# A change to a kernel

A Trainium2 kernel in Tile. Each change is traced through the code before it is run; then its result is given, and at the end why.

## The inputs

From the reference program:

~~~python
D_MODEL = 1024
BATCH = 1
SEQ = 256
DEPTH = 2
GRID_W = 64
CTX_LEN = 256
HEAD_DIM = 64
A_HEADS = 4
A_KV_HEADS = 2
A_BLOCK = 128
A_WINDOW = 128
ROPE_BASE = 10000.0
SSD_HEADS = 8
SSD_HEAD_DIM = 64
SSD_INNER = SSD_HEADS * SSD_HEAD_DIM
SSD_GROUPS = 2
SSD_STATE = 64
SSD_CONV = 5
SSD_CHUNK = 128
SSD_CONV_DIM = SSD_INNER + 2 * SSD_GROUPS * SSD_STATE
NA_HEADS = 4
NA_WIN_ROWS = 8
NA_WIN_COLS = 16
A_WIDTH = A_HEADS * HEAD_DIM
NA_WIDTH = NA_HEADS * HEAD_DIM
D_MIX = A_WIDTH + SSD_INNER + NA_WIDTH
A_IN = (A_HEADS + 2 * A_KV_HEADS) * HEAD_DIM
SSD_IN = SSD_INNER + SSD_CONV_DIM + 2 * SSD_HEADS
NA_IN = 3 * NA_WIDTH
N_IN = A_IN + SSD_IN + NA_IN
MOE_GROUPS = 4
MOE_EXPERTS = 8
MOE_TOPK = 2
D_EXPERT = 256
N_MOD = 6
RMS_EPS = 1e-6
NEG_INF = -1e30
kernel_name = 'hybrid_parallel_heads_diffusion_trunk'
F32 = jnp.float32
~~~

The reference program's inputs, by name, type and shape:

~~~text
x: float32 [1, 256, 1024]
c: float32 [1, 1024]
ctx: float32 [1, 256, 1024]
c_ctx: float32 [1024]
w_mod: float32 [2, 1024, 6144]
b_mod: float32 [2, 6144]
g_mix: float32 [2, 1024]
w_in: float32 [2, 1024, 2576]
attn_sink: float32 [2, 4]
ssd_conv_w: float32 [2, 5, 768]
ssd_conv_b: float32 [2, 768]
ssd_dt_bias: float32 [2, 2, 8]
ssd_a_log: float32 [2, 2, 8]
ssd_d: float32 [2, 8]
ssd_norm_g: float32 [2, 512]
na_rpb: float32 [2, 4, 15, 31]
w_out: float32 [2, 1024, 1024]
g_ffn: float32 [2, 1024]
w_router_group: float32 [2, 1024, 4]
b_router_group: float32 [2, 4]
w_router_expert: float32 [2, 1024, 32]
b_router_expert: float32 [2, 32]
w_exp_gate: float32 [2, 4, 8, 1024, 256]
w_exp_up: float32 [2, 4, 8, 1024, 256]
w_exp_down: float32 [2, 4, 8, 256, 1024]
g_final: float32 [1024]
~~~

## The kernel

This version passes the check below. Parts that the changes do not touch are left out, as marked.

~~~python
from contextlib import ExitStack
import concourse.bass as bass
import concourse.tile as tile
from concourse import mybir
from concourse._compat import with_exitstack
F32 = mybir.dt.float32
FR = mybir.dt.float32r
BF = mybir.dt.bfloat16
I32 = mybir.dt.int32
AF = mybir.ActivationFunctionType
ALU = mybir.AluOpType
AX = mybir.AxisListType
PSUM = bass.MemoryType.PSUM
DRAM = bass.MemoryType.DRAM
P = 128
D = 1024
KD = 8
# ... lines 18 to 33 left out
def backbone(ctx: ExitStack, tc, I, out, dbg=None):
    nc = tc.nc
    V, S, G, T = nc.vector, nc.scalar, nc.gpsimd, nc.tensor
    def dump(name, ap):
        if dbg is not None and name in dbg:
            nc.scalar.dma_start(dbg[name], ap)
    per = ctx.enter_context(tc.tile_pool(name="per", bufs=1))
    ring = ctx.enter_context(tc.tile_pool(name="ring", bufs=1))
    o1 = ctx.enter_context(tc.tile_pool(name="o1", bufs=1))
    psum = ctx.enter_context(tc.tile_pool(name="psum", bufs=1, space=PSUM))
    dram = ctx.enter_context(tc.tile_pool(name="dram", bufs=1, space=DRAM))
    BANKS = {"mm": 2, "sp": 2, "tp": 1, "ys": 1, "sd": 1, "mod": 1}
    def ps(tag, shape=(P, 512)):
        return psum.tile(list(shape), F32, tag=tag, name=tag, bufs=BANKS[tag])
    RING = {"w": 3, "x4": 4, "sp": 2, "xn": 1, "m": 1}
    NRING2 = (4, 5)
    def slot(tag, dtype=F32):
        return ring.tile([P, 2048], dtype, tag=tag, name=tag, bufs=RING[tag])
    def unit(src, tag="w", line=None):
        n = src.shape[-1]
        t = slot(tag)
# ... lines 55 to 58 left out
    def bcast_row(tile_, src, eng=nc.scalar):
        eng.dma_start(tile_, bass.AP(tensor=src.tensor, offset=src.offset, ap=[[0, P]] + list(src.ap)[-1:]))
    class Line:
        def __init__(self):
            self.last = None
        def __call__(self, i_):
            if self.last is not None:
                tc.add_manual_dep(i_.ins, self.last.ins.name,
                                  mybir.DependencyInfo(mybir.DependencyClass.NoSync, mybir.DependencyReason.DATA),
                                  reason="order on an engine")
            self.last = i_
# ... lines 70 to 72 left out
    x01 = [per.tile([P, 2, D], F32, name=f"x{i}") for i in range(2)]
# ... lines 74 to 86 left out
    modrow = dram.tile([2, 2, 4, D], F32, name="modrow")
    h2d = dram.tile([512, D], F32, name="h2d")
    MD = {}
    def mod_setup(pool, first):
# ... lines 91 to 102 left out
        else:
            start_pool(G.memset(cc, 0.0))
# ... lines 105 to 107 left out
        MD.update(cc=cc, bm=bm, pool=pool, m=slot("m"))
    mcols = {}
    def mod_gen(l, q):
# ... lines 111 to 124 left out
        msb = MD["pool"].tile([P, 512], F32, tag="msb", name="msb", bufs=1)
# ... lines 126 to 149 left out
    def rstd_of(pool, ss, n, cnt, line=None, dve_line=None):
# ... lines 151 to 155 left out
        i_ = G.tensor_tensor(rs, ms, nhalf[:, 0:cnt], op=ALU.pow)
# ... lines 157 to 159 left out
    def eight(n, dtype=F32):
        m = 2048 // n
        ts = [o1.tile([P, m, n], dtype, tag=tag, name=tag) for tag in (("oA", "oB") if m == 4 else ("oA",))]
        def at(k, cols=slice(0, n), n_=None):
            return ts[k // m][:, k % m if n_ is None else slice(k % m, k % m + n_), cols]
        return at
    ncopy = [0]
    def pcopy(dst, src):
        ncopy[0] += 1
        if ncopy[0] % 2:
            S.copy(dst, src)
        else:
            V.tensor_copy(dst, src)
    def squares(t, hv, bank="sp"):
        S.activation(ps(bank), X[t][:, hv * 512:(hv + 1) * 512], AF.Square, accum_out=ssx[:, t, hv:hv + 1])
    def split(w, n, eng=V):
        wh, wl = (a[:, :n] for a in slot("sp", FR).rearrange("p (a n) -> a p n", a=2))
        S.copy(wh, w)
        eng.tensor_tensor(wl, w, wh.bitcast(F32), op=ALU.subtract)
        return wh, wl
    def wunit(l, u):
        if (l, u) in pre:
            return pre.pop((l, u))
        return unit(I["win"][l, u], line=load_line if l else None)
    pre = {}
    def mixers(l):
# ... lines 186 to 188 left out
        with ExitStack() as es:
            big = es.enter_context(tc.tile_pool(name=f"abig{l}", bufs=1))
            tp = es.enter_context(tc.tile_pool(name=f"atmp{l}", bufs=1))
            sm = es.enter_context(tc.tile_pool(name=f"asm{l}", bufs=6))
            def s2(shape, name):
                return tp.tile([P] + shape, F32, tag="s2", name=name, bufs=6)
            def t4(shape, name, dtype=F32):
                return tp.tile([P] + shape, dtype, tag="t4", name=name, bufs=4)
            def t2(shape, name):
                return tp.tile([P] + shape, F32, tag="t2", name=name, bufs=5)
# ... lines 199 to 201 left out
            def fetch_slab(m):
                if m in (0, 4, 7):
                    t = big.tile([P, 6, NTK], F32, tag="xc", name="xc").rearrange("p k n -> p (k n)")[:, 0:2048]
                else:
                    t = MD["m"] if m in (2, 6) else slot("w" if m == 3 else "xn")
                nc.sync.dma_start(t, I["wmod"][0, 0, m])
                slabs.append(t)
            if l == 0:
                fetch_slab(0)
                pre[0, 0] = slot("w")
# ... lines 212 to 220 left out
            masks = big.tile([P, 4 * P], FR, name="masks")
# ... lines 222 to 232 left out
            def tables():
                i_ = nc.sync.dma_start(cw, I["convw"][l])
                if l:
                    load_line(i_)
# ... lines 237 to 256 left out
            xh_, xl_ = ([slot("x4", FR).rearrange("p (k n) -> p k n", k=4) for _ in range(2)] for _ in range(2))
# ... lines 258 to 261 left out
            def modulate(k, n, s, x_, eng=V):
                seg = slice(s * 256, (s + 1) * 256)
                start_dve(V.tensor_copy(xh(k, seg, n), x_))
                eng.tensor_tensor(xl(k, seg, n), x_, xh(k, seg, n).bitcast(F32), op=ALU.subtract)
            def transposed(k2, s, xn):
                p = ps(("sp", "sp", "ys", "sd", "tp", "mod", "ys", "sd")[2 * k2 + s], (P, 2, 256))
                for kk in range(2):
                    for i in range(2):
                        k = k2 * 2 + kk
                        T.transpose(p[:, kk, i * P:(i + 1) * P], xn[i][:, k * P:(k + 1) * P], ident)
# ... lines 272 to 294 left out
            def part(i):
                parts.append([a.rearrange("p (k m) -> p k m", k=2) for a in
                              split(w01[i // 2][:, (i % 2) * 1024:(i % 2 + 1) * 1024], 1024, G)])
            def main(k, tiles):
                wh, wl = (a[:, k % 2] for a in parts[k // 2])
                for c in tiles:
                    cs = slice(c * P, (c + 1) * P)
                    start_pe(T.matmul(acc[c], wh[:, cs], xh(k)[:, 0], start=(k == 0), stop=False))
                    start_pe(T.matmul(acc[c], wh[:, cs], xl(k)[:, 0], start=False, stop=False))
                    start_pe(T.matmul(acc[c], wl[:, cs], xh(k)[:, 0], start=False, stop=(k == KD - 1)))
            if l == 0:
                acc = [ps("mm"), ps("mm"), ps("sp"), ps("sp")]
# ... lines 307 to 314 left out
                for t in range(4):
                    for hv in range(2):
                        squares(t, hv, "sp")
                s1 = sm.tile([P, 4], F32, tag="ss", name="s1")
                V.tensor_tensor(s1, ssx[:, :, 0], ssx[:, :, 1], op=ALU.add)
                rs = rstd_of(sm, s1, D, 4)
# ... lines 321 to 334 left out
                def columns(m, t):
# ... lines 336 to 343 left out
                    for s in range(2):
                        seg = slice(s * 256, (s + 1) * 256)
                        b_ = bc[:, m, s:s + 1]
# ... lines 347 to 349 left out
                        if s:
                            start_dve(V.tensor_scalar_add(h_, xf(m, seg), b_))
                        else:
                            start_act(S.activation(h_, xf(m, seg), AF.Identity, bias=b_))
                    for s in range(2):
                        seg = slice(s * 256, (s + 1) * 256)
                        start_dve(V.scalar_tensor_tensor(xl(m, seg)[:, 0], xf(m, seg), bc[:, m, s:s + 1],
                                                         xh(m, seg)[:, 0].bitcast(F32), op0=ALU.add,
                                                         op1=ALU.subtract))
# ... lines 359 to 363 left out
                rsb = t4([NTK], "rsb")
# ... lines 365 to 382 left out
                pre.update({(0, u): wunit(0, u) for u in (3, 4)})
                tl = Tiles([(2, 0), (2, 1)])
            else:
                acc = []
                tl = Tiles((u, i) for u in range(3) for i in range(2))
                xn = eight(D // 2)
                xn = [xn(2 * t, n_=2).rearrange("p k n -> p (k n)") for t in range(4)]
                s1 = sm.tile([P, 4], F32, tag="ss", name="s1")
                V.tensor_tensor(s1, ssx[:, :, 0], ssx[:, :, 1], op=ALU.add)
                rs = rstd_of(sm, s1, D, 4, start_pool)
                mod_setup(tp, False)
                start_pool(G.tensor_copy(identb, ident))
                for t in range(4):
                    if t == 2:
                        S.activation(xn[t], X[t], AF.Copy, scale=rs[:, t:t + 1])
                    else:
                        V.tensor_scalar_mul(xn[t], X[t], rs[:, t:t + 1])
                ac, bc = mcols[l, 0, "a"], mcols[l, 0, "b"]
                for k2 in range(4):
                    for s in range(2):
                        p = transposed(k2, s, xn[2 * s:2 * s + 2])
# ... lines 404 to 412 left out
                        modulate(2 * k2, 2, s, x_, V if s else G)
# ... lines 414 to 437 left out
            for ct in range(6):
# ... lines 439 to 443 left out
                G.memset(xp[:, :, 0:2], 0.0)
                G.memset(xp[:, :, 258:260], 0.0)
                S.copy(xp[:, :ns, 2:258], pv)
                yh = s2([2, 256], "yh")
                S.activation(yh[:, :ns], pv, AF.Identity, bias=cb[:, ct:ct + 1], scale=cw[:, ct, 2:3])
                for k in (0, 1, 3, 4):
                    V.scalar_tensor_tensor(yh[:, :ns], xp[:, :ns, k:k + 256], cw[:, ct, k:k + 1], yh[:, :ns],
                                           op0=ALU.mult, op1=ALU.add)
                th = s2([2, 256], "th")
                S.activation(th[:, :ns], yh[:, :ns], AF.Tanh)
                V.scalar_tensor_tensor(xc[:, ct, :n].rearrange("p (s n) -> p s n", s=ns), th[:, :ns], 1.0,
                                       yh[:, :ns], op0=ALU.add, op1=ALU.mult)
# ... lines 456 to 461 left out
            outs = [ps(b) for b in (("tp", "ys", "sd", "sp") if l == 0 else ("mm", "mm", "sp", "sp"))]
            wN(wn, 400, outs)
            for t, p in enumerate(outs):
                V.tensor_tensor(u0[:, t, :], p[:, 0:16], dtb, op=ALU.add)
                S.copy(vt[:, t, :], p[:, 16:400])
            mods(l, 4 if need_ctx else 0)
            ab = sm.tile([P, 4, 16], F32, tag="sp0", name="ab", bufs=1)
            ee = sm.tile([P, 4, 16], F32, tag="sp1", name="ee", bufs=1)
            e2 = sm.tile([P, 4, 16], F32, tag="sp2", name="e2", bufs=1)
            q = sm.tile([P, 4, 16], F32, tag="sp3", name="q", bufs=1)
            V.scalar_tensor_tensor(ab, u0, -1.0, u0, op0=ALU.mult, op1=ALU.max)
            S.activation(ee, ab, AF.Exp, scale=-1.0)
            V.tensor_scalar_add(ab, ee, 2.0)
            V.reciprocal(ab, ab)
            V.tensor_tensor(ee, ee, ab, op=ALU.mult)
# ... lines 477 to 481 left out
            V.tensor_scalar_max(ab, u0, 0.0)
            V.scalar_tensor_tensor(dt, q, 2.0, ab, op0=ALU.mult, op1=ALU.add)
            av = s2([4, 16], "av")
            V.tensor_tensor(av, dt, alg[:, None, :].to_broadcast([P, 4, 16]), op=ALU.mult)
            avh = big.tile([P, 4, 16], FR, name="avh")
            avl = big.tile([P, 4, 16], FR, name="avl")
            V.tensor_copy(avh, av)
            V.tensor_tensor(avl, av, avh.bitcast(F32), op=ALU.subtract)
# ... lines 490 to 501 left out
            xnat = slot("xn").rearrange("p (t n) -> p t n", t=4)
# ... lines 503 to 524 left out
            def advance(st0, t, d, st, name):
                o = big.tile([P, 4, 64], F32, name=name)
                V.tensor_tensor(o, st0, tot[:, t, d, :, None].to_broadcast([P, 4, 64]), op=ALU.mult)
                V.tensor_tensor(o, o, st, op=ALU.add)
# ... lines 529 to 540 left out
            def ssd_chunk(t):
                tok = slice(t * P, (t + 1) * P)
                M = {}
                for g in range(2):
                    for d, tri in ((0, triLE), (1, triGE)):
                        m_ = t4([2, 4, P], "M", FR)
                        for i, a_ in enumerate((avh, avl)):
                            (G if d and i else V).tensor_tensor(
                                m_[:, i], tri[:, None, :].to_broadcast([P, 4, P]),
                                a_[:, t, 8 * d + 4 * g:8 * d + 4 * g + 4, None].bitcast(F32).to_broadcast([P, 4, P]),
# ... lines 551 to 564 left out
                for g in range(2):
# ... lines 566 to 572 left out
                    W, W2 = (t2([4, P], "W") for _ in range(2))
                    G.tensor_tensor(W, triLE[:, None, :].to_broadcast([P, 4, P]),
                                    dt[:, t, 4 * g:4 * g + 4, None].to_broadcast([P, 4, P]), op=ALU.mult)
                    G.tensor_tensor(W2, triGE[:, None, :].to_broadcast([P, 4, P]),
                                    dt[:, t, 8 + 4 * g:8 + 4 * g + 4, None].to_broadcast([P, 4, P]), op=ALU.mult)
                    G.tensor_tensor(W, W, W2, op=ALU.add)
# ... lines 579 to 618 left out
            def z_post(y, p):
                silu_half(y, p, 512)
                return [oT(2, n_=4)]
            def q_post(y, p):
                S.activation(y, p, AF.Copy, scale=0.125)
                return [oT(0, n_=2), oT(6, n_=2)]
            def ssd_gate(s):
# ... lines 626 to 638 left out
                rn = rstd_of(sm, pn[:, 0:2], 512, 2)
# ... lines 640 to 652 left out
            def attn_pair(kT, seg, voff, oidx, sinks=None, wmask=False, bias=None):
# ... lines 654 to 656 left out
                PT = [t4([4, 256], "PT") for _ in range(2)]
                for qb in range(2):
                    q0 = seg * 256 + qb * P
                    sps = []
                    for hf in range(2):
                        r = slice(64 * hf, 64 * hf + 64)
                        sp = ps("sp")
                        sps.append(sp)
                        T.matmul(sp[:, :n], oT(oidx, slice(q0, q0 + P))[r], kT[r, k0 * P:k0 * P + n],
                                 start=True, stop=not wmask)
                    for hf in range(2):
                        sp = sps[hf]
                        if wmask:
                            o = (1 - qb) * P
                            T.matmul(sp[:, o:o + P], identb, mb[:, qb], start=False, stop=True)
                        if bias is not None:
                            V.tensor_tensor(sp[:, 0:256], sp[:, 0:256], bias[hf][:, qb, :], op=ALU.add)
                        mx = sm.tile([P, 1], F32, tag="mx", name="mx")
                        V.tensor_reduce(mx, sp[:, :n], axis=AX.X, op=ALU.max)
                        if sinks is not None:
# ... lines 677 to 680 left out
                        l_ = sm.tile([P, 1], F32, tag="l", name="l_")
                        S.activation(pr[:, :n], sp[:, :n], AF.Exp, bias=mx, accum_out=l_)
                        if sinks is not None:
                            es_ = sm.tile([P, 1], F32, tag="es", name="es_")
# ... lines 685 to 707 left out
            def attn_N(i):
                nb = []
                for hf in range(2):
                    b_ = t2([2, 256], "nb")
                    nc.scalar.dma_start(b_, I["nab"][l, 2 * i + hf])
                    nb.append(b_)
# ... lines 714 to 719 left out
            if need_ctx:
# ... lines 721 to 725 left out
                S.copy(kA, tile_())
# ... lines 727 to 731 left out
                S.copy(kN[:, 0], tile_())
# ... lines 733 to 736 left out
                S.copy(kN[:, 1], tile_())
# ... lines 738 to 743 left out
            else:
                tl = Tiles([(5, 0), (5, 1), (6, 0)])
                S.copy(kA, tl.next())
                rope(kA[:, 0:256])
                S.copy(kN[:, 0], tl.next())
                S.copy(kN[:, 1], tl.next())
# ... lines 750 to 764 left out
            for k in range(KD):
                dump(f"oT{l}{k}", oT(k))
        return oT
    def projection_and_experts(l, oT):
        nt = 4 if l == 0 else 2
        nj = 2 if l == 0 else 1
        with ExitStack() as es:
            big = es.enter_context(tc.tile_pool(name=f"bbig{l}", bufs=1))
            tmp = es.enter_context(tc.tile_pool(name=f"btmp{l}", bufs=1))
# ... lines 774 to 788 stand in the diff
            fetched, extra = {}, [0]
            fetch_line = Line()
            route_line = Line()
            def eunit(c, rest=False, eng=nc.sync, part=None, line=None):
                if c in fetched:
                    return fetched.pop(c)
                p_, i, e = c // 6, c % 6 // 2, c % 2
                src = I["wexp"][l, p_ + 16 * e, i]
                if rest:
                    tag = rest_turn[extra[0] % len(rest_turn)]
                    extra[0] += 1
# ... lines 800 to 807 stand in the diff
                if tag in RING:
                    t = slot(tag)
                elif tag == "x1":
# ... lines 811 to 816 stand in the diff
                    t = ring2.tile([P, 2048], F32, tag="w2", name="w2", bufs=R2)
                if part:
                    part.append((t, src))
                else:
                    ordered(line, eng.dma_start(t, src))
                return [t[:, h * D:(h + 1) * D] for h in range(2)]
            def prefetch(*cs, line=None):
                for c in cs:
                    fetched[c] = eunit(c, line=line)
            wo = [unit(I["wout"][l, i], "w" if i < 3 else "sp").rearrange("p (k n) -> p k n", k=4) for i in range(4)]
# ... lines 827 to 833 stand in the diff
            bcast_row(br, I["br"][l], nc.sync)
            iotk = big.tile([P, P], F32, name="iotk")
            bcast_row(iotk, I["iotk"], nc.sync)
# ... lines 837 to 852 stand in the diff
                for k in range(KD):
                    T.matmul(p[:, 0:36], mcols[l, 1, "b"][:, k, j:j + 1].to_broadcast([P, P]), wr[:, k, :],
                             start=(k == 0), stop=(k == KD - 1))
                l_ = big.tile([P, 36], F32, name=f"lb{j}")
                V.tensor_tensor(l_, p[:, 0:36], br, op=ALU.add)
                w_ = wr if j == nj - 1 else big.tile([P, KD, 36], F32, name=f"wra{j}")
                V.tensor_tensor(w_, wr, mcols[l, 1, "a"][:, :, j:j + 1].to_broadcast([P, KD, 36]), op=ALU.mult)
                wra.append(w_)
                lb.append(l_)
            def rtile(shape, name, dtype=F32):
                return rt.tile([P] + shape, dtype, name=name)
# ... lines 864 to 869 left out
            O2 = sm.tile([P, nt, 2, 32], F32, tag="hT", name="O2", bufs=1)
# ... lines 871 to 873 left out
            if on_pe:
                SV = rtile([nt, 16], "SV")
                h2h = big.tile([P, nt, D], FR, name="h2h")
                h2l = big.tile([P, nt, D], FR, tag="h2l", name="h2l")
# ... lines 878 to 880 left out
            G.memset(base, 0.0)
            G.memset(base[0:1], 1.0)
            G.memset(base[32:33, :, 16:32], 512.0)
            def over(x_, *shape):
                return x_.to_broadcast([P] + list(shape))
            def small(shape, name):
                return sm.tile([P] + shape, F32, tag=name, name=name, bufs=1)
            def first_max(src, w, shape, m_, o_, name):
                c_ = small(shape[:2], name)
                wb = over(C(w)[:, None, None, :], *shape)
                V.tensor_reduce(m_, src, axis=AX.X, op=ALU.max)
                V.tensor_tensor(o_, src, over(m_[:, :, :, None], *shape), op=ALU.is_equal)
                V.tensor_tensor(o_, o_, wb, op=ALU.mult)
                V.tensor_reduce(c_, o_, axis=AX.X, op=ALU.max)
                V.tensor_tensor(o_, wb, over(c_[:, :, :, None], *shape), op=ALU.is_equal)
            def route(t0, t1):
# ... lines 897 to 899 left out
                os_ = [O2[:, ts, k].rearrange("p t (g e) -> p t g e", g=4) for k in range(2)]
                sel = sm.tile([P, 256], F32, tag="hg", name="sel", bufs=1)[:, 0:32 * n]
                sel = sel.rearrange("p (t g e) -> p t g e", t=n, g=4)
                first_max(le, "w8", [n, 4, 8], m1[:, ts], os_[0], "c1")
                V.scalar_tensor_tensor(sel, os_[0], -1e30, le, op0=ALU.mult, op1=ALU.add)
                first_max(sel, "w8", [n, 4, 8], m2[:, ts], os_[1], "c2")
                first_max(L[:, ts, None, 0:4], "w4", [n, 1, 4], gmax[:, ts], gone[:, ts], "cg")
                for o_ in os_:
# ... lines 908 to 924 left out
            def table(A_, t0, t1, line=None):
# ... lines 926 to 930 left out
                if on_pe:
# ... lines 932 to 942 left out
            def weights():
                ge, gs, e2 = small([nt, 4], "ge"), small([nt, 1], "gs"), small([nt, 1], "e2")
                route_line(V.tensor_tensor(m2, m2, m1, op=ALU.subtract))
                V.tensor_tensor(ge, L[:, :, 0:4], over(gmax, nt, 4), op=ALU.subtract)
# ... lines 947 to 956 left out
                V.tensor_tensor(wr_, wk, wp[:, :, 0], op=ALU.subtract)
                V.tensor_copy(wp[:, :, 1], wr_)
                V.tensor_tensor(wr_, wr_, wp[:, :, 1], op=ALU.subtract)
# ... lines 960 to 962 left out
                                    over(wp[:, :, :, k:k + 1], nt, 3, 16), op=ALU.mult)
            def project(t, hv, line=None):
                cs = slice(hv * 512, (hv + 1) * 512)
                p = ps("mm")
                for k in range(KD):
                    T.matmul(p, oT(k, slice(t * P, (t + 1) * P)), wo[2 * hv + k // 4][:, k % 4, :],
                             start=(k == 0), stop=(k == KD - 1))
                ordered(line, V.tensor_tensor(p, p, gr[:, t // 2, cs], op=ALU.mult))
                ordered(line, V.tensor_tensor(X[t][:, cs], X[t][:, cs], p, op=ALU.add))
# ... lines 972 to 986 stand in the diff
                    p = ps("sp", (P, 4, P))
                    for k in range(4):
                        T.transpose(p[:, k, :], X[t][:, (k4 * 4 + k) * P:(k4 * 4 + k + 1) * P], ident)
                    return p
                if last:
                    if not on_pe:
                        prefetch(2, line=load_line)
                    route(0, t)
                S.copy(xT[:, 0:4, :], transposed(0))
# ... lines 996 to 1002 stand in the diff
                    for k in ks:
                        T.matmul(pl[:, 0:36], xT[:, k, :], wra[j][:, k, :], start=(k == 0), stop=(k == KD - 1))
                logits(range(4))
                p = transposed(1)
                ordered(line, V.tensor_copy(xT[:, 4:6, :], p[:, 0:2]))
                S.copy(xT[:, 6:8, :], p[:, 2:4])
# ... lines 1009 to 1014 stand in the diff
                    G.tensor_tensor(h2[:, 512:D], X[t][:, 512:D], a2[j][:, 512:D], op=ALU.mult)
                rs = rstd_of(sm, s1, D, 1, dve_line=line)
                if last:
                    table(A1, 0, t, line)
                    if not on_pe:
                        line(V.scalar_tensor_tensor(h2[:, 0:512], h2[:, 0:512], rs, b2[j][:, 0:512], op0=ALU.mult,
                                                    op1=ALU.add))
                        S.activation(h2[:, 512:D], h2[:, 512:D], AF.Copy, scale=rs)
                        G.tensor_tensor(h2[:, 512:D], h2[:, 512:D], b2[j][:, 512:D], op=ALU.add)
                ordered(line, V.scalar_tensor_tensor(L[:, t, :], pl[:, 0:36], rs, lb[j], op0=ALU.mult, op1=ALU.add))
                if last:
                    route(t, nt)
                    rank(t, nt)
                    table(A1, t, nt)
# ... lines 1029 to 1035 stand in the diff
                        V.scalar_tensor_tensor(h2l[:, t], X[t], rs, h2h[:, t].bitcast(F32), op0=ALU.mult,
                                               op1=ALU.subtract)
                else:
                    for hv in range(2):
                        cs = slice(hv * 512, (hv + 1) * 512)
                        if not last:
                            V.scalar_tensor_tensor(h2[:, cs], X[t][:, cs], rs, a2[j][:, cs], op0=ALU.mult, op1=ALU.mult)
                            G.tensor_tensor(h2[:, cs], h2[:, cs], b2[j][:, cs], op=ALU.add)
                        i_ = (nc.sync if last else nc.scalar).dma_start(h2d[t * P:(t + 1) * P, cs], h2[:, cs])
                        if last:
                            load_line(i_)
            for i in range(2):
                dump(f"xa{l}{i}", x01[i])
            dump(f"L{l}", L)
            pp = ps("tp")
            for t in range(nt):
                T.matmul(pp[:, 0:32], onesb, Mb[:, t, :], start=(t == 0), stop=(t == nt - 1))
# ... lines 1053 to 1061 stand in the diff
                for j in range(nj):
                    g2.append(t[:, j * D:(j + 1) * D])
                    row(l, j, 5, g2[j])
            if l:
                rows_g2()
            def tokens(t):
                if not on_pe:
# ... lines 1069 to 1075 stand in the diff
                                                    bass.IndirectOffsetOnAxis(ap=itok[:, p_:p_ + 1], axis=0),
                                                    bounds_check=nt * P - 1, oob_is_err=False))
            def moe_round(first):
                A_, xg_ = A1, xg1
                if not (first or on_pe):
                    xg_ = tokens(slot("m").rearrange("p (i n) -> p i n", i=2))
                if not first:
                    A_ = sm.tile([P, 2, nt, P], BF, tag="st", name="A_", bufs=1)
                    table(A_, 0, nt)
                tokv = sm.tile([P, 16], F32, tag="tokv", name="tokv")
                slots(A_, Bc, tokv, "ys")
                if not on_pe:
                    itok = sm.tile([P, 16], I32, tag="itok", name="itok")
                    i_ = V.tensor_scalar_add(itok, tokv, BIGIDX)
                    if first:
                        route_line(i_)
# ... lines 1092 to 1098 stand in the diff
                for t in range(nt):
                    V.tensor_scalar_add(tokt[:, t], tokv, -float(t * P))
                wsl = sm.tile([P, 16], F32, tag="wsl", name="wsl")
                slots(A_, Bw, wsl, "sd")
                if nj == 2:
                    isx = sm.tile([P, 16], F32, tag="isx", name="isx")
                    isc = sm.tile([P, 16], F32, tag="isc", name="isc")
                    V.tensor_scalar(isx, tokv, 256.0 - BIGIDX, None, op0=ALU.is_lt)
                    V.tensor_scalar(isc, tokv, 256.0 - BIGIDX, None, op0=ALU.is_ge)
                if first:
# ... lines 1109 to 1113 left out
                def gather_pe(q):
                    a_, b_ = mcols[l, 1, "a"], mcols[l, 1, "b"]
                    sel = sm.tile([P, nt, 2, P], FR, tag="selg", name="sel_", bufs=1)
# ... lines 1117 to 1119 left out
                    xT = xg_.rearrange("p a b -> p (a b)").rearrange(
                        "p (k n) -> p k n", k=KD)
                    for k2 in range(4):
                        pq = ps("sp", (P, 2, 2 * P))
# ... lines 1124 to 1130 left out
                        S.activation(xT[:, k], pq[:, 0], AF.Identity, bias=b_[:, k, 0:1], scale=a_[:, k, 0:1])
                        k = 2 * k2 + 1
                        V.tensor_scalar(xT[:, k], pq[:, 1], a_[:, k, 0:1], b_[:, k, 0:1], op0=ALU.mult, op1=ALU.add)
                    return [xT[:, :, 0:P], xT[:, :, P:2 * P]]
                def gather_dma(p_):
                    xT = ab("xT").rearrange("p (k n) -> p k n", k=KD)
                    for k4 in range(2):
                        pq = ps("sp", (P, 4, P))
                        for k in range(4):
                            kk = k4 * 4 + k
                            behind(T.transpose(pq[:, k, :], xg_[:, p_ % 2, kk * P:(kk + 1) * P], ident))
                        pcopy(xT[:, k4 * 4:k4 * 4 + 4, :], pq)
                    fetch_tokens(xg_, itok, p_ + 2)
                    return xT
                def gate_up(ph, xT, ws, ks):
                    for k in ks:
                        for e in range(2):
                            behind(T.matmul(ph[64 * e:64 * e + 64, :], xT[:, k, 64 * e:64 * e + 64],
                                            ws[e][k // 4][k % 4 // 2][:, k % 2 * 512:k % 2 * 512 + 512],
                                            start=(k == 0), stop=(k == KD - 1)))
                def silu_up(ph):
                    hg = sm.tile([P, 256], F32, tag="hg", name="hg", bufs=1)
# ... lines 1153 to 1156 left out
                def gate_rows(p_):
                    if nj == 1:
                        return g2[0]
                    gs_ = ab("gs_")
                    S.activation(gs_, g2[1], AF.Copy, scale=isc[:, p_:p_ + 1])
                    V.scalar_tensor_tensor(gs_, g2[0], isx[:, p_:p_ + 1], gs_, op0=ALU.mult, op1=ALU.add)
                    return gs_
                def hidden(hg):
                    pq = ps("mm", (P, 2, P))
                    for f in range(2):
                        behind(T.transpose(pq[:, f, :], hg[:, f * P:(f + 1) * P], ident))
                    hT_ = sm.tile([P, 2, P], F32, tag="hT", name="hT_", bufs=1)
                    S.copy(hT_, pq)
                    return hT_
                def down(hT_, ws, pys=None, hvs=range(2)):
                    pys = pys or [ps("ys"), ps("sd")]
                    for hv, f, e in [(hv, f, e) for hv in hvs for f in range(2) for e in range(2)]:
                        behind(T.matmul(pys[hv][64 * e:64 * e + 64, :], hT_[:, f, 64 * e:64 * e + 64],
                                        ws[e][2][f][:, hv * 512:hv * 512 + 512],
# ... lines 1176 to 1199 stand in the diff
                    for (t, hv), bank in zip(tv, banks):
                        cs = slice(hv * 512, (hv + 1) * 512)
                        st = st_[:, t * P:(t + 1) * P]
                        pa = part[t, hv] = ps(bank)
                        behind(T.matmul(pa, st, yh[:, cs], start=True, stop=False))
                        behind(T.matmul(pa, st, yl[:, cs], start=False, stop=False))
                    return part
                def combine(y, tv, banks, part=(), final=False):
                    yh, yl, st_, yo = y
                    part, begun = dict(part), set(part)
                    for (t, hv), bank in zip(tv, banks):
                        if (t, hv) not in begun:
                            part[t, hv] = ps(bank)
                        pa = part[t, hv]
                        cs = slice(hv * 512, (hv + 1) * 512)
                        st = st_[:, t * P:(t + 1) * P]
                        if yo is not None and hv:
                            behind(T.matmul(pa, st.bitcast(F32), yo[:, cs], start=(t, hv) not in begun, stop=True))
                            continue
                        behind(T.matmul(pa, st, yh[:, cs], start=(t, hv) not in begun, stop=False))
                        behind(T.matmul(pa, st, yl[:, cs], start=False, stop=True))
                    for t, hv in tv:
                        cs = slice(hv * 512, (hv + 1) * 512)
                        V.tensor_tensor(X[t][:, cs], X[t][:, cs], part[t, hv], op=ALU.add)
                        if final:
                            squares(t, hv, "mm" if nt == 4 else "sp")
                xTs, y = {}, None
                def gather(p_):
                    if p_ in xTs or p_ > 15:
                        return
                    if on_pe:
                        xTs[p_], xTs[p_ + 1] = gather_pe(p_ // 2)
                    else:
                        xTs[p_] = gather_dma(p_)
                gather(0)
                h1, h2 = ([(t, hv) for t in range(i * nt // 2, (i + 1) * nt // 2) for hv in range(2)] for i in range(2))
                four = ("sp", "sp", "mod", "tp")
                def fetch(p_, ws, parts, part=None):
                    for i in parts:
                        for e in range(2):
                            ws[e].append(eunit(p_ * 6 + i * 2 + e, not first, part=part))
                def start(p_):
                    ws = [[], []]
                    fetch(p_, ws, range(3 if p_ < 14 else 2))
                    return ps("mm"), ws
                ahead, k0, hg = None, 0, None
                for p_ in range(16):
                    last = p_ == 15
                    ph, ws = ahead or start(p_)
                    gate_up(ph, xTs[p_], ws, range(k0, KD))
                    ahead, k0 = None, 0
                    if not g2:
                        rows_g2()
                    gs_ = gate_rows(p_)
                    hg = silu_up(ph) if not last else hg
                    pys = None
                    if last:
                        hT_ = hidden(hg)
                        pys = down(hT_, ws, hvs=(0,))
                    if last and on_pe:
                        part = opened(y, h1 + h2, four)
                    elif y:
                        combine(y, h1, four)
                    if on_pe:
                        if y and not last:
                            combine(y, h2, four[len(h1):])
                        if p_ % 2 == 0:
                            ahead, k0 = start(p_ + 1), 2
                            gate_up(ahead[0], xTs[p_ + 1], ahead[1], (0,))
                        if not last:
                            hT_ = hidden(hg)
                        if ahead:
                            gate_up(ahead[0], xTs[p_ + 1], ahead[1], (1,))
                        gather(p_ + 1)
                    else:
                        if not last:
                            hT_ = hidden(hg)
                            if y:
                                combine(y, h2, four)
                        gather(p_ + 1)
                    if p_ == 14:
# ... lines 1281 to 1283 left out
                        for c, ws_ in ((14, ws), (15, ahead[1])):
                            part = [None]
                            fetch(c, ws_, (2,), part)
                            for hv in range(2):
                                for t_, src in part[1:]:
                                    t_, src = (a_.rearrange("p (f h n) -> p f h n", f=2, h=2)[:, :, hv]
                                               for a_ in (t_, src))
                                    nc.sync.dma_start(t_, src)
                        hg = silu_up(ahead[0])
                    pys = down(hT_, ws, pys, (1,) if last else range(2))
                    y_, y = y, outputs(p_, pys, gs_, last)
                if on_pe:
                    combine(y, sorted(h1 + h2, key=lambda a_: a_[1]), four, part, True)
                else:
                    for hv, banks in enumerate((("mm", "mm", "sp", "sp"), ("mod", "tp", "ys", "sd"))):
# ... lines 1299 to 1305 stand in the diff
                for t in range(2):
                    s1 = sm.tile([P, 1], F32, tag="s1", name="s1")
                    V.tensor_tensor(s1, ssx[:, t, 0:1], ssx[:, t, 1:2], op=ALU.add)
                    rss.append(rstd_of(sm, s1, D, 1, dve_line=line))
                for t, o in enumerate(os_):
                    rs = rss[t]
                    S.activation(o[:, 0:512], o[:, 0:512], AF.Copy, scale=rs)
                    line(V.scalar_tensor_tensor(o[:, 512:D], X[t][:, 512:D], rs, gl[:, 512:D], op0=ALU.mult,
                                                op1=ALU.mult))
                    for hv in range(2):
                        cs = slice(hv * 512, (hv + 1) * 512)
                        nc.sync.dma_start(out[0, t * P:(t + 1) * P, cs], o[:, cs])
            moe_round(True)
            if l == 1:
                gl = slot("w")[:, 0:D]
                bcast_row(gl, I["gfin"], nc.sync)
                final_norm()
            else:
                pre.update({(1, u): wunit(1, u) for u in range(RING["w"])})
                for i in range(2):
                    pre[1, 0, i] = split(pre[1, 0][:, i * 1024:(i + 1) * 1024], 1024, G)
# ... lines 1327 to 1343 left out
    start_pe, start_dve, start_act, start_pool, load_line = (Line() for _ in range(5))
    def mods(l, n):
        for _ in range(n):
# ... lines 1347 to 1350 left out
def _constants(np):
# ... lines 1352 to 1365 left out
    inv = (f(1.0) / (f(10000.0) ** (np.arange(0, 32, 2, dtype=f) / f(32)))).astype(f)
# ... lines 1367 to 1377 left out
    put("w4", np.arange(4, 0, -1)[None, :])
# ... lines 1379 to 1388 left out
def _pack(inputs):
# ... lines 1390 to 1397 left out
    o["cst"][:, n:n + w] = a["b_mod"][0, :2 * D].reshape(2 * KD, P).T
# ... lines 1399 to 1401 left out
    o["xc"] = np.concatenate([a["x"][0], a["ctx"][0]], 0).reshape(4, P, D).transpose(1, 0, 2)
    o["cc"] = np.stack([a["c"][0].reshape(KD, P).T, a["c_ctx"].reshape(KD, P).T], -1)
    o["wmod"] = a["w_mod"].reshape(L, KD, P, 3, 4, 2, 256).transpose(0, 3, 1, 2, 5, 4, 6).reshape(L, 3, KD, P, 2048)
    o["wmod"][0, 0] = a["w_mod"][0][:, :2 * D].reshape(KD, P, 2, KD, P).transpose(3, 1, 0, 2, 4).reshape(KD, P, 2048)
# ... lines 1406 to 1457 left out
    cs = np.clip(cq - 8, 0, 48)
    valid = (cq[None, :] >= cs[:, None]) & (cq[None, :] < cs[:, None] + 16)
# ... lines 1460 to 1471 left out
    dn = a["w_exp_down"].reshape(L, NEXP, 1, 2, P, D).transpose(0, 1, 2, 4, 3, 5).reshape(L, NEXP, 1, P, 2048)
# ... lines 1473 to 1475 left out
def kernel(**inputs):
# ... lines 1477 to 1482 left out
    arrays, I = {}, {}
    for name, a in _pack(inputs).items():
        arrays[f"in_{name}_dram"] = a
        I[name] = nc.dram_tensor(f"in_{name}_dram", a.shape, _mybir.dt.from_np(a.dtype), kind="ExternalInput").ap()
    out = nc.dram_tensor("out_0_dram", (1, 256, D), _mybir.dt.from_np(_np.dtype("float32")), kind="ExternalOutput").ap()
# ... lines 1488 to 1491 left out
~~~

## The check

Each version is built for the chip and then run in the instruction-level simulator with its race detector on. The run must end, and the outputs must be finite and agree with the reference within bounds. A version can fail by a data race, a semaphore race, a deadlock, NaN or inf, wrong values, a read of memory that it has not written, or a refusal by the build. The simulator fills memory that was never written with NaN and refuses most reads of bytes that still belong to an earlier tile. Tile gives a tile its slot at its first write; tiles of one tag take their slots in the order in which the code first writes them, while other ready work may be reordered; a deadlock over slots is found when the kernel is built. The race detector takes semaphore waits and drains, with what follows from them, as order. Queue order serves between TensorE's matmuls and transposes, except in the row-tile case below; on another engine it does not order a compute instruction's write after an earlier compute instruction's read, whatever the distance. It also counts as data races, when nothing orders them, two engines on one PSUM bank and 32-partition quadrant, reads included; two matmuls from different row tiles of one tiling mode into one bank and quadrant; and two Pool instructions in which different Q7 cores both read or both write the same 16 partitions, the cores being counted from each operand's start partition. A wait on an engine's compute instruction covers its earlier compute instructions. Most reads of SBUF or PSUM bytes last written under another tensor's name are refused, padding included.

## Change 1, to the kernel above

~~~diff
--- before.py
+++ after.py
@@ -774,15 +774,22 @@
             sm = es.enter_context(tc.tile_pool(name=f"bsm{l}", bufs=2))
             rt = es.enter_context(tc.tile_pool(name=f"brt{l}", bufs=1))
             ring2 = es.enter_context(tc.tile_pool(name=f"ring2{l}", bufs=1))
-            def t4(shape, name, dtype=F32):
-                return tmp.tile([P] + shape, dtype, tag="t4", name=name, bufs=4)
+            def ta(shape, name, dtype=F32):
+                return tmp.tile([P] + shape, dtype, tag="ta", name=name, bufs=2)
             def ab(name):
-                return tmp.tile([P, D], F32, tag="ab", name=name, bufs=4)
+                return tmp.tile([P, D], F32, tag="ab", name=name, bufs=2)
+            def tmp8(tag):
+                return tmp.tile([P, 2048], F32, tag=tag, name=tag)
+            def spare(dtype=F32):
+                return slot("m" if l == 0 else "x4", dtype)
             R2 = NRING2[l]
             more = [] if l == 0 else ["x1"]
-            first_turn = ["sp"] + 4 * ["x4"] + ["m"] + R2 * ["w2"] + more + 3 * ["w"] + ["sp", "oB", "xn"]
+            if l == 0:
+                first_turn = ["sp"] + 4 * ["x4"] + ["m"] + R2 * ["w2"] + 3 * ["w"] + ["sp", "oB", "xn", "ab8", "tb"]
+            else:
+                first_turn = ["sp"] + 4 * ["x4"] + ["m", "tb"] + R2 * ["w2"] + more + 3 * ["w"] + ["sp", "oB", "xn"]
             rest_turn = 4 * ["x4"] + ["xn"] + R2 * ["w2"] + ([] if l == 0 else ["oB"] + 2 * ["sp"] + ["m"] + more)
-            early = {0: "g2", 2: "t4", 3: "t4"} if l == 0 else {2: "t4", 3: "t4"}
+            early = {0: "g2", 2: "tb", 3: "ta"} if l == 0 else {3: "ta"}
             c_ = [c for c in [*range(88), *range(90, 94), 88, 89, 94, 95] if c not in early]
             turn = {c: first_turn[j % len(first_turn)] for j, c in enumerate(c_)}
             turn.update(early)
@@ -800,8 +807,8 @@
                 else:
                     tag = turn[c]
                 line = fetch_line if eng is G else line
-                if tag == "t4":
-                    hs = [t4([D], "w4") for _ in range(2)]
+                if tag == "ta":
+                    hs = [ta([D], "w4") for _ in range(2)]
                     for h in range(2):
                         ordered(line, eng.dma_start(hs[h], src[:, h * D:(h + 1) * D]))
                     return hs
@@ -811,6 +818,8 @@
                     t = x01[1].rearrange("p t n -> p (t n)")
                 elif tag == "oB":
                     t = o1.tile([P, 2048], F32, tag="oB", name="oB")
+                elif tag in ("tb", "ab8"):
+                    t = tmp8(tag)
                 elif tag == "g2":
                     t = big.tile([P, 2048], F32, tag="g2", name="g2")
                 else:
@@ -827,7 +836,7 @@
             gr = slot("xn").rearrange("p (j n) -> p j n", j=2)
             for j in range(nj):
                 row(l, j, 2, gr[:, j])
-            prefetch(0, 1, *range(4, 9 if l == 0 else 8))
+            prefetch(*((0, 1, *range(4, 9)) if l == 0 else (0, 1, 2, *range(4, 8))))
             wr = sm.tile([P, KD, 36], F32, tag="selg", name="wr", bufs=1)
             nc.sync.dma_start(wr, I["wr"][l])
             br = big.tile([P, 36], F32, name="br")
@@ -837,16 +846,18 @@
             on_pe = l == 1
             a2, b2 = [], []
             if not on_pe:
-                gf = t4([D], "gf")
+                gf = ta([D], "gf")
                 bcast_row(gf, I["gffn"][l], nc.sync)
             for j in range(0 if on_pe else nj):
-                a_, b_ = ab("a2"), ab("b2")
+                a_, b_ = (ab("a2"), ab("b2")) if j == 0 else [tmp8("ab8").rearrange("p (i n) -> p i n", i=2)] * 2
+                if j:
+                    a_, b_ = a_[:, 0], b_[:, 1]
                 row(l, j, 4, a_)
                 row(l, j, 3, b_)
                 V.scalar_tensor_tensor(a_, a_, 1.0, gf, op0=ALU.add, op1=ALU.mult)
                 a2.append(a_)
                 b2.append(b_)
-            prefetch(*range(9, 12) if l == 0 else range(8, 12))
+            prefetch(*range(9, 13) if l == 0 else range(8, 14))
             wra, lb = [], []
             for j in range(nj):
                 p = ps("tp")
@@ -972,15 +983,17 @@
                 squares(t, hv, "mod")
             for t in range(nt):
                 project(t, 0)
-            prefetch(12, 13)
+            prefetch(*((13, 14) if l == 0 else (14, 15)))
+            if not on_pe:
+                h2b = tmp8("tb").rearrange("p (i n) -> p i n", i=2)
             A1 = sm.tile([P, 2, nt, P], BF, tag="st", name="A1", bufs=1)
             for t in range(nt):
                 last = t == nt - 1
                 j = t // 2
                 line = Line() if last else None
-                xT = t4([KD, P], "xT")
+                xT = ta([KD, P], "xT")
                 if not on_pe:
-                    h2 = (ab if last else t4)(*([] if last else [[D]]), "h2")
+                    h2 = ab("h2") if last else h2b[:, t % 2]
                     if last:
                         G.tensor_tensor(h2[:, 0:512], X[t][:, 0:512], a2[j][:, 0:512], op=ALU.mult)
                 def transposed(k4):
@@ -996,7 +1009,7 @@
                 project(t, 1, line)
                 if last:
                     if not on_pe:
-                        prefetch(14, line=load_line)
+                        prefetch(15, line=load_line)
                     rank(0, t, line)
                 pl = ps("tp")
                 def logits(ks):
@@ -1009,6 +1022,8 @@
                 logits(range(4, KD))
                 if last and not on_pe:
                     prefetch(3, line=load_line)
+                if last:
+                    xg1 = o1.tile([P, 2, D], F32, tag="oA", name="xg_")
                 s1 = sm.tile([P, 1], F32, tag="s1", name="s1")
                 ordered(line, V.tensor_tensor(s1, ssx[:, t, 0:1], ssx[:, t, 1:2], op=ALU.add))
                 if last and not on_pe:
@@ -1029,7 +1044,7 @@
                 if on_pe:
                     S.activation(h2h[:, t], X[t], AF.Copy, scale=rs)
                     if last:
-                        xr = t4([D], "xr")
+                        xr = xg1[:, 0]
                         S.activation(xr, X[t], AF.Copy, scale=rs)
                         G.tensor_tensor(h2l[:, t], xr, h2h[:, t].bitcast(F32), op=ALU.subtract)
                     else:
@@ -1053,9 +1068,9 @@
             cmx = rtile([1], "cmx")
             nri = rtile([1], "nri", I32)
             if l == 0:
-                prefetch(15, line=load_line)
+                prefetch(16, line=load_line)
             else:
-                prefetch(2, 3)
+                prefetch(3)
             g2 = []
             def rows_g2():
                 t = big.tile([P, 2 * D if l == 0 else D], F32, tag="g2", name="g2")
@@ -1069,7 +1084,7 @@
                     for i in range(2):
                         G.memset(t[:, i, :], 0.0)
                 return t
-            xg1 = tokens(o1.tile([P, 2, D], F32, tag="oA", name="xg_"))
+            tokens(xg1)
             def fetch_tokens(xg_, itok, p_):
                 if p_ < 16:
                     fetch_line(G.indirect_dma_start(xg_[:, p_ % 2, :], None, h2d[0:nt * P, :],
@@ -1092,7 +1107,7 @@
                     for p_ in range(2):
                         fetch_tokens(xg_, itok, p_)
                     if first:
-                        fetched.update({c: eunit(c, eng=G) for c in (16, 17)})
+                        fetched.update({c: eunit(c, eng=G) for c in (17, 18)})
                 if first:
                     weights()
                 tokt = sm.tile([P, nt, 16], F32, tag="tokt", name="tokt")
@@ -1176,24 +1191,29 @@
                                         start=(f == 0), stop=(f == 1)))
                     return pys
                 def outputs(p_, pys, gs_, last):
-                    final = last and on_pe
-                    yo = t4([D], "yo") if on_pe or not last else ab("yo")
-                    yh, yl = (t4([D], n_, FR) for n_ in ("yh", "yl"))
+                    yo = None
+                    if last:
+                        yh = spare(FR)
+                        yh, yl = yh[:, 0:D], yh[:, D:2 * D]
+                        if on_pe:
+                            yo = spare()
+                        st_ = (spare(FR) if on_pe else ring2.tile([P, 2048], FR, tag="w2", name="st_", bufs=R2))
+                        st_ = st_[:, 0:nt * P]
+                    else:
+                        yh, yl = (ta([D], n_, FR) for n_ in ("yh", "yl"))
+                        st_ = sm.tile([P, nt * P], FR, tag="st", name="st_", bufs=1)
                     for hv, py in enumerate(pys):
                         cs = slice(hv * 512, (hv + 1) * 512)
-                        V.scalar_tensor_tensor(yo[:, cs], py, wsl[:, p_:p_ + 1], gs_[:, cs], op0=ALU.mult, op1=ALU.mult)
-                        if final and hv:
+                        if yo is not None and hv:
+                            V.scalar_tensor_tensor(yo[:, cs], py, wsl[:, p_:p_ + 1], gs_[:, cs], op0=ALU.mult,
+                                                   op1=ALU.mult)
                             continue
-                        S.copy(yh[:, cs], yo[:, cs])
-                        (G if last and hv else V).tensor_tensor(yl[:, cs], yo[:, cs], yh[:, cs].bitcast(F32),
-                                                                op=ALU.subtract)
-                    if last and not on_pe:
-                        st_ = tmp.tile([P, nt * P], FR, tag="ab", name="st_", bufs=4)
-                    else:
-                        st_ = sm.tile([P, nt * P], FR, tag="st", name="st_", bufs=1)
+                        V.scalar_tensor_tensor(py, py, wsl[:, p_:p_ + 1], gs_[:, cs], op0=ALU.mult, op1=ALU.mult)
+                        S.copy(yh[:, cs], py)
+                        V.tensor_tensor(yl[:, cs], py, yh[:, cs].bitcast(F32), op=ALU.subtract)
                     V.tensor_tensor(st_.rearrange("p (t n) -> p t n", t=nt), over(iotk[:, None, :], nt, P),
                                     over(tokt[:, :, p_:p_ + 1], nt, P), op=ALU.is_equal)
-                    return yh, yl, st_, yo if final else None
+                    return yh, yl, st_, yo
                 def opened(y, tv, banks):
                     yh, yl, st_, _ = y
                     part = {}
@@ -1299,7 +1319,8 @@
                         tv = [(t, hv) for t in (2, 3, 0, 1)]
                         combine(y, tv, banks, opened(y_, tv[:2], banks), True)
             def final_norm():
-                os_ = [t4([D], "o") for _ in range(2)]
+                os_ = spare().rearrange("p (t n) -> p t n", t=2)
+                os_ = [os_[:, t] for t in range(2)]
                 for t, o in enumerate(os_):
                     G.tensor_tensor(o[:, 0:512], X[t][:, 0:512], gl[:, 0:512], op=ALU.mult)
                 line, rss = Line(), []
~~~

### Trace

1. Hunks in order.
- `t4` (4 slots) becomes `ta` (2). `ab` drops from 4 slots to 2. One-slot 8 KiB tags `tb` and `ab8` appear, with `spare` (ring `m` or `x4`). `first_turn` and `early` change.
- `eunit` gains the `ta`, `tb` and `ab8` branches.
- The first prefetch differs by layer. Layer 0 takes `a2[1]`, `b2[1]` from `ab8`. The second prefetch grows by one unit in layer 0 and two in layer 1.
- Layer-0 `h2` for t = 0..2 moves into `h2b` (`tb`). `xT` uses `ta`. Later prefetch numbers shift.
- `xg1` is created earlier, and layer 1's `xr` uses `xg1[:, 0]`.
- `outputs` works in place in PSUM. The last pass uses `spare` and, in layer 0, a `w2` slot for `st_`.
- `final_norm` uses one `spare` tile.

2. Space per partition. Before, layer 0 had `t4` 16 KiB plus `ab` 16 KiB. Now it has `ta` 8, `ab` 8, `ab8` 8, `tb` 8, the same 32 KiB. Layer 1 on the printed lines never reaches `ab` (`nj == 1` returns `g2[0]`, and the gather is `gather_pe`), so 16 KiB of `t4` becomes `ta` 8 plus `tb` 8. There is no growth.

3. Layer-0 turn table. `first_turn` has 1+4+1+4+3+5 = 18 entries, and units 0, 2, 3 are early. So c1 is `sp`, 4–7 `x4`, 8 `m`, 9–12 `w2`, 13–15 `w`, 16 `sp`, 17 `oB`, 18 `xn`, 19 `ab8`, 20 `tb`, 21 `sp` again. In the last cycle 75 is `sp`, 76–79 `x4`, 80 `m`, 81–84 `w2`, 85–87 `w`, 90 `sp`, 91 `oB`, 92 `xn`, 93 `ab8`, 88 `tb`, 89 `sp`, 94 and 95 `x4`. The order in `c_` matches the fetch order at the end: 84–87, 90–93, 88, 89, 94, 95.

4. Can a layer-0 prefetch wait on something later? `wo` holds three `w` and one `sp`. `prefetch(13, 14)` follows all `project(t, 0)`, which frees `wo[0]` and `wo[1]`. `prefetch(15, line=load_line)` follows `project(3, 1)`, which frees `wo[2]`. Unit 16 (`sp`) follows too, so `wo[3]` is free. Units 17 and 18, issued from `G`, need `oT`'s second half and `gr`, both finished by the last `project`. No cycle.

5. `tb` in layer 0. `h2b` is written for t = 0, 1, 2 at halves 0, 1, 0. The t = 2 writes must wait for t = 0's DMA; it is one tile, so Tile tracks it. The unchanged `prefetch(2, line=load_line)` runs when `last`, after t = 2's stores in the code. Those stores go out on `nc.scalar` and do not depend on `load_line`. Unit 2 is then read in pass 0, and c20 follows in pass 3.

6. `ta` in layer 0, two slots: `gf`, xT0, xT1 (after `gf`), xT2, xT3, then unit 3's two halves. `prefetch(3)` stands after `logits(range(4, KD))` of t = 3, so both `xT` are finished. `yh`, `yl` of pass 0 come after `gate_up(0)` has read unit 3. From then on `yh(p)`, `yl(p)` fill both slots until `combine(y, h1)` and `combine(y, h2)` in pass p+1, both ahead of `outputs(p+1)`. In pass 15 of layer 0 `h2` stays uncombined, which would block a new pair, but the last `yh`, `yl` come from `spare`. Closed.

7. `ab` in layer 0: a2[0], b2[0]. Then `h2` for t = 3, whose writes follow a2[0]'s last use at t = 1. Then xT(0) takes the other slot, and `gs_(0)` takes `h2`'s after its store. In pass p `gather(p+1)` comes after `gate_up(p)`, so xT(p+1) replaces xT(p) while `gs_(p)` is held. `gate_rows(p+1)` follows `outputs(p)`. Pass 14's gather of 15 fits the same way. Lines 1281–1283 are left out, and nothing printed shows an additional `ab` there.

8. `ab8`: the right-hand list multiplies one tile by two, so `a_[:, 0]` and `b_[:, 1]` are the two halves of the same tile. They are released after t = 3; c19 is fetched in pass 3. The tile is 2048 wide, as `part`'s rearrange needs for c88 in `tb`.

9. Layer-1 table: 19 entries, only c3 early. c0 `sp`, 1, 2, 4, 5 `x4`, 6 `m`, 7 `tb`, 8–12 `w2` (five slots), 13 `x1`, 14–16 `w`. The first prefetch takes 0, 1, 2, 4–7; the second takes 8–13; then 14 and 15 use the two freed `w`. `x01[1]` at c13 is written earlier than before. Layer 1 has `nt` 2, so the experts use X[0], X[1] only, and mixers' reads precede the DMA in the code and are tracked. c3 in `ta` follows the loop, with both `xT` finished.

10. Layer-1 end: 78–81 `x4`, 82 `m`, 83 `tb`, 84–87 and 90 `w2`, 91 `x1`, 92, 93, 88 `w`, 89 `sp`, 94 `oB`, 95 `xn`. The `x4` units all belong to pass 13. `yh`/`yl`, `yo` and `st_` take three of the four slots and `final_norm` the fourth. If a later round uses `rest_turn` (15 entries), fetch indices 90–93 are `x4` and hold c92, c93, c88, c89, consumed in `gate_up(15)` and `down(14)` before `outputs(15)`. Fine.

11. Layer-0 spares: `m` last held c80 of pass 13. In a non-first round `m` is the token tile, but its last read is `gather(15)` in pass 14. `st_` in `w2` has freed slots from 81–84, or in a rest round from three of indices 86–89 and from 95, all read before.

12. `xg1` and `xr`. Do `oT`'s bytes end before `xr` is written? `project(last, 1)` is earlier in code, and Tile allocates at the first write, here the activation into `xg1[:, 0]`. In layer 0 the first write is the memset in `tokens`. `gather_pe` overwrites `xr` after Pool's subtract, in one tracked tile. Pool's operands are in SBUF.

13. `outputs` in PSUM. `V.scalar_tensor_tensor(py, py, ...)` has one PSUM tensor input, writes fp32, and the scalar and `gs_` are in SBUF. The Trainium skill's PSUM page allows at most one PSUM tensor input and wants 4-byte VectorE writes. `S.copy(yh, py)` follows by data, and `V.tensor_tensor(yl, py, yh)` waits for the copy, so the two engines never meet on the bank. The Pool subtract is gone; GpSimd could not read `py`. The next matmuls into `ys`/`sd` come after the subtract through the tile's release.

14. Unwritten reads at the end? With `yo` set, the second half of `yh`/`yl` is not written, and `combine` takes `yo[:, cs]` with `st.bitcast(F32)` and continues. `yo`'s first half is not read. `opened` receives pass 14's tuple, whose halves are both written. In layer 0 `yo` is None and both halves are written. The rounding chain gives the same numbers as before.

15. `final_norm`: the two halves of one `spare` tile are each written in full (in each, Pool columns 0:512 and Vector columns 512:D) before their stores. Closed.

16. No fault is found. The riskiest new access is the two-slot `ta` pair across passes 14 and 15 of layer 0; `if last: yh = spare(FR)` closes it. Next is the in-place `py`, closed by the data chain from multiply to copy to subtract. The forecast is a pass, with residual doubt over slot order in left-out lines.

Verdict before the run: it passes the check (chance of passing: 84 in 100).

### Result

The version passed the check.

## Why change 1 passed

A near version deadlocked:

~~~text
DeadlockException: Deadlock detected!
Tile sp_6856 (needed by I-6857, InstTensorCopy from kernel.py::177) is waiting for a slot of tag 'sp' (without tag= or offset=, a tile's tag is its name) of pool 'ring' (bufs=2); all of that tag's slots are held by sp_4840, sp_4843.
Tile m_4769 (needed by I-4773, InstTensorTensor from kernel.py::1210) is waiting for a slot of tag 'm' (without tag= or offset=, a tile's tag is its name) of pool 'ring' (bufs=1); all of that tag's slots are held by m_4768.
If the tiles on a line above must be live at the same time, raise bufs= for their tag or give some of them another tag.
  line 1506, in kernel: with _tile.TileContext(nc) as tc:
~~~

From that version to this one:

~~~diff
--- before.py
+++ after.py
@@ -850,5 +850,7 @@
                 bcast_row(gf, I["gffn"][l], nc.sync)
             for j in range(0 if on_pe else nj):
-                a_, b_ = (tmp8("ab8")[:, i * D:(i + 1) * D] for i in range(2)) if j else (ab("a2"), ab("b2"))
+                a_, b_ = (ab("a2"), ab("b2")) if j == 0 else [tmp8("ab8").rearrange("p (i n) -> p i n", i=2)] * 2
+                if j:
+                    a_, b_ = a_[:, 0], b_[:, 1]
                 row(l, j, 4, a_)
                 row(l, j, 3, b_)
@@ -1192,5 +1194,6 @@
                     yo = None
                     if last:
-                        yh, yl = (spare(FR).rearrange("p (i n) -> p i n", i=2)[:, i] for i in range(2))
+                        yh = spare(FR)
+                        yh, yl = yh[:, 0:D], yh[:, D:2 * D]
                         if on_pe:
                             yo = spare()
~~~

The weak place is `outputs` on layer 0's last pass, where `spare` is `slot("m")` and the ring gives `"m": 1`. The code keeps it right by asking once: `yh = spare(FR)`, then `yh, yl = yh[:, 0:D], yh[:, D:2 * D]`. One tile of 2048 columns holds both halves, so the high and low parts live together in the only slot.

The near version wrote `(spare(FR).rearrange("p (i n) -> p i n", i=2)[:, i] for i in range(2))`. A generator evaluates its whole expression on each trip, so `spare` ran twice and made two `m` tiles. The message says m_4769, needed by InstTensorTensor I-4773, waits while m_4768 holds the slot. Counted from the second hunk, line 1210 of that version is the subtraction into `yl`, with m_4768 as `yh`. The subtraction reads `yh`, so `yh` cannot be released before it, and `yl` could never get a slot. The sp_6856 line is likely a consequence: later work behind the stuck one holds both `sp` slots. The first hunk removes the same double call on `ab8`, also a tag of one slot, but the message names no `ab8` tile.

The rule, from the code and the message, is that tiles live together need as many slots as there are calls. In layer 1 `spare` draws on four `x4` slots, and four calls fit: `yh`/`yl`, `yo`, `st_` and `final_norm`.

The trace in hindsight. The forecast was right. Step 16 named the line `if last: yh = spare(FR)`, and step 11 showed the `m` slot free by then; step 10 counted `yh`/`yl` as one slot in layer 1. The trace never set one `spare` call against `"m": 1` for layer 0, the point on which the near version failed. The recount agrees: 18 and 19 turn entries, 15 rest entries, 32 KiB of temporaries in layer 0. Steps 4 and 12 rested on the left-out `oT` setup, step 9 on the left-out `X`, and step 7 on the left-out lines it mentions. The pass settles those doubts for the build and simulator; no chip run is shown.

To carry over. When a change cuts a buffer into halves from a one-slot tag, count the calls that create a tile: a call in the item expression of a generator or comprehension runs once per item, and two tiles that are live together deadlock on one slot.
